# A change to a kernel

A Trainium2 kernel in Tile for eight cores. Each change is traced through the code before it is run; then its result is given, and at the end why.

## The inputs

From the reference program:

~~~python
D_MODEL = 1024
BATCH = 1
SEQ = 2048
DEPTH = 2
GRID_W = 64
CTX_LEN = 256
HEAD_DIM = 64
BLOCK_Q = 128
ROPE_THETA = 10000.0
EPS = 1e-6
NEG_INF = -1e30
A_HEADS = 8
A_KV_HEADS = 2
B_HEADS = 8
NA_ROWS = 8
NA_COLS = 16
C_HEADS = 4
D_HEADS = 8
D_KV_HEADS = 2
D_WINDOW = 128
MIX_EVEN = (A_HEADS + B_HEADS) * HEAD_DIM
MIX_ODD = C_HEADS * 2 * HEAD_DIM + D_HEADS * HEAD_DIM
EVEN_SPLITS = (A_HEADS * HEAD_DIM, A_KV_HEADS * HEAD_DIM, A_KV_HEADS * HEAD_DIM,
               B_HEADS * HEAD_DIM, B_HEADS * HEAD_DIM, B_HEADS * HEAD_DIM, MIX_EVEN)
ODD_SPLITS = (C_HEADS * 2 * HEAD_DIM, C_HEADS * 2 * HEAD_DIM, C_HEADS * 2 * HEAD_DIM,
              D_HEADS * HEAD_DIM, D_KV_HEADS * HEAD_DIM, D_KV_HEADS * HEAD_DIM, MIX_ODD)
IN_EVEN = sum(EVEN_SPLITS)
IN_ODD = sum(ODD_SPLITS)
N_EVEN = (DEPTH + 1) // 2
N_ODD = DEPTH // 2
SCALE = HEAD_DIM ** -0.5
kernel_name = 'hybrid_prefix_dit_block'
_drawn_inputs = setup_float32
def setup_float32(seed: int = 0) -> dict:
    key = jax.random.key(0)
    ks = jax.random.split(key, 17)
    f32 = jnp.float32
    def nrm(k, shape, s):
        return jax.random.normal(k, shape, f32) * s
    return {
        'x': nrm(ks[0], (BATCH, SEQ, D_MODEL), 1.0),
        'c': nrm(ks[1], (BATCH, D_MODEL), 1.0),
        'ctx': nrm(ks[2], (BATCH, CTX_LEN, D_MODEL), 1.0),
        'c_ctx': nrm(ks[3], (D_MODEL,), 1.0),
        'w_mod': nrm(ks[4], (DEPTH, D_MODEL, 3 * D_MODEL), 0.5 * D_MODEL ** -0.5),
        'b_mod': nrm(ks[5], (DEPTH, 3 * D_MODEL), 0.02),
        'w_in_even': nrm(ks[6], (N_EVEN, D_MODEL, IN_EVEN), D_MODEL ** -0.5),
        'w_out_even': nrm(ks[7], (N_EVEN, MIX_EVEN, D_MODEL), MIX_EVEN ** -0.5),
        'a_q_norm': 1.0 + nrm(ks[8], (N_EVEN, HEAD_DIM), 0.02),
        'a_k_norm': 1.0 + nrm(ks[9], (N_EVEN, HEAD_DIM), 0.02),
        'b_rpb': nrm(ks[10], (N_EVEN, B_HEADS, 2 * NA_ROWS - 1, 2 * NA_COLS - 1), 0.1),
        'w_in_odd': nrm(ks[11], (N_ODD, D_MODEL, IN_ODD), D_MODEL ** -0.5),
        'w_out_odd': nrm(ks[12], (N_ODD, MIX_ODD, D_MODEL), MIX_ODD ** -0.5),
        'c_lambda': nrm(ks[13], (N_ODD, 4, HEAD_DIM), 0.1),
        'c_subln': 1.0 + nrm(ks[14], (N_ODD, 2 * HEAD_DIM), 0.02),
        'd_sinks': nrm(ks[15], (N_ODD, D_HEADS), 0.5),
        'final_norm': 1.0 + nrm(ks[16], (D_MODEL,), 0.02),
    }
def setup_float32(seed=0):
    import zlib
    import numpy as np
    out = dict(_drawn_inputs(seed))
    spreads = {}
    factors = {'ctx': 3.459,
     'b_mod': 4.96,
     'a_q_norm': 8.0,
     'a_k_norm': 8.0,
     'b_rpb': 42.059,
     'c_lambda': 8.0,
     'c_subln': 37.469,
     'd_sinks': 64.0,
     'final_norm': 8.107}
    for name, (base, spread) in spreads.items():
        noise = np.random.default_rng([zlib.crc32(name.encode()), seed]).standard_normal(out[name].shape)
        drawn = base * np.exp(spread * noise) if base else spread * noise
        out[name] = jnp.asarray(drawn.astype(out[name].dtype))
    for name, factor in factors.items():
        out[name] = (out[name] * factor).astype(out[name].dtype)
    return out
def setup_inputs():
    return {k: jnp.asarray(v).astype(jnp.bfloat16) for k, v in setup_float32(0).items()}
~~~

## The kernel

This version passes the check below. Parts that the changes do not touch are left out, as marked.

~~~python
import numpy as np
import ml_dtypes
import concourse.bass as bass
from concourse import bass_isa, mybir
from concourse.kernels.custom_comms.mesh import tile_mesh_allgather_device, tile_mesh_alltoall_device
F32, BF = mybir.dt.float32, mybir.dt.bfloat16
AF = mybir.ActivationFunctionType
ALU = mybir.AluOpType
AX = mybir.AxisListType
RG = [list(range(8))]
NT = 288
EPS = 1e-6
# ... lines 13 to 34 left out
def _tables():
    p = np.arange(128)
    ident = np.eye(128)
    blk = (p[:, None] // 64 == p[None, :] // 64).astype(np.float32)
    perm = np.zeros((128, 128))
# ... lines 40 to 77 left out
    rope = np.zeros((8, 128, 2, NT), np.float32)
    for r in range(8):
        t = r * 256 + np.arange(256)
        row, col = (t // 64).astype(np.float32), (t % 64).astype(np.float32)
        for d in range(128):
            f = inv[d % 16]
            ang = (row if (d % 64) < 32 else col) * f
            rope[r, d, 0, :256] = np.cos(ang)
            rope[r, d, 1, :256] = np.sin(ang)
            rope[r, d, 0, 256:] = 1.0
# ... lines 88 to 90 left out
    return _bf(cst), _bf(m.reshape(128, -1)), rope, edge
def kernel(tc, ins, outs):
# ... lines 93 to 101 left out
    V, S, G, T = nc.vector, nc.scalar, nc.gpsimd, nc.tensor
    import contextlib
    with contextlib.ExitStack() as st:
        P1 = st.enter_context(tc.sbuf_pool(name="p1", bufs=1))
        PW = st.enter_context(tc.sbuf_pool(name="pw", bufs=1))
        P2 = st.enter_context(tc.sbuf_pool(name="p2", bufs=2))
# ... lines 108 to 114 left out
        def mm(o, l, r, start, stop):
            i = T.matmul(o, lhsT=l, rhs=r, start=start, stop=stop, skip_group_check=True)
            return tc.keep_in_program_order(i) if pin[0] else i
        def tr(o, i_, idn):
            i = T.transpose(o, i_, idn)
            return tc.keep_in_program_order(i) if pin[0] else i
        def s_tile():
            return PS.tile([128, 1024], F32, name="s_ps", tag="s")
        def a_tile():
            return PA.tile([128, 512], F32, name="a_ps", tag="a")
# ... lines 125 to 128 left out
        def body(safe):
            pin[0] = False
            def wload(src, c0, n, tag, after=None):
# ... lines 132 to 134 left out
                v = src.rearrange("(k p) n -> p k n", p=128)
# ... lines 136 to 158 left out
            rope = P1.tile([128, 2, NT], F32, name="rope")
            nc.sync.dma_start(out=rope[:], in_=rope_d[bass.ds(pid, 1)].rearrange("o p a t -> p (o a) t"))
            ident = cstT[:, 0:128]
            blk = cstT[:, 128:256]
            ones = cstT[:, 256:384]
            perm = cstT[:, 384:512]
# ... lines 165 to 168 left out
            eps = P1.tile([128, 1], F32, name="eps")
            G.memset(eps[:], EPS)
            scq = P1.tile([128, 1], F32, name="scq")
            G.memset(scq[0:64, :], 0.125)
            G.memset(scq[64:128, :], 1.0)
            mhalf = P1.tile([128, 8], F32, name="mhalf")
            G.memset(mhalf[:], -0.5)
            S.preload_act_table_set("natural_log_exp_and_others")
            rcs = P1.tile([128, 64], F32, name="rcs")
            G.memset(rcs[:], 1.0)
            shc = P1.tile([128, 1], F32, name="shc")
            G.memset(shc[:], -CD_SHIFT)
# ... lines 181 to 185 left out
            S.activation(out=ce[:], in_=cT[:, 0:16], func=AF.Exp, scale=-1.0)
            V.tensor_scalar(out=ce[:], in0=ce[:], scalar1=1.0, scalar2=None, op0=ALU.add)
# ... lines 188 to 191 left out
            for l in range(2):
                m_ = P1.tile([128, 8, 6], F32, name=f"mods{l}")
                mods.append(m_)
                modv.append(m_[:].rearrange("p r (j v) -> p (r j) v", j=3))
                sc1.append(P1.tile([128, 8, 2], F32, name=f"sc1{l}"))
            modms = [P1.tile([128, 3, 2], F32, name=f"modm{l}") for l in range(2)]
            def modulate(l):
                modm = modms[l]
                mp = a_tile()
                for j in range(3):
                    for k in range(8):
                        mm(mp[:, 2 * j:2 * j + 2], wm[l][:, k, 128 * j:128 * j + 128], sc_[:, :, k], j == 0 and k == 0, k == 7)
                V.tensor_tensor(out=modm[:], in0=mp[:, 0:6].rearrange("p (j v) -> p j v", j=3),
                                in1=cT[:, 16 + 3 * l:19 + 3 * l].unsqueeze(2).to_broadcast([128, 3, 2]), op=ALU.add)
                tile_mesh_allgather_device(tc, mods[l][:], modm[:].rearrange("p a b -> p (a b)"), "R p f -> S p R f", replica_groups=RG)
                V.tensor_scalar(out=sc1[l][:], in0=modv[l][:, 8:16], scalar1=1.0, scalar2=None, op0=ALU.add)
# ... lines 208 to 212 left out
            gq = P1.tile([128, 2], F32, name="gq")
            V.tensor_scalar(out=gq[:, 0:1], in0=gp_[:, 0:1], scalar1=0.125, scalar2=None, op0=ALU.mult)
            V.tensor_copy(out=gq[:, 1:2], in_=gp_[:, 1:2])
# ... lines 216 to 225 left out
            def hmod(u, l):
                h = P1.tile([128, 8, NT], BF, name=f"h{l}", tag="h")
                for k in range(8):
                    if k % 2:
                        S.activation(out=h[:, k, 0:256], in_=u[:, k, 0:256], func=AF.Identity, scale=sc1[l][:, k, 0:1], bias=modv[l][:, k, 0:1])
                    else:
                        V.tensor_scalar(out=h[:, k, 0:256], in0=u[:, k, 0:256], scalar1=sc1[l][:, k, 0:1], scalar2=modv[l][:, k, 0:1], op0=ALU.mult, op1=ALU.add)
                hc = P2.tile([128, 8, 32], F32, name="hc", tag="rs")
                V.tensor_tensor(out=hc[:], in0=u[:, :, 256:NT], in1=sc1[l][:, :, 1:2].to_broadcast([128, 8, 32]), op=ALU.mult)
                V.tensor_tensor(out=h[:, :, 256:NT], in0=hc[:], in1=modv[l][:, 0:8, 1:2].to_broadcast([128, 8, 32]), op=ALU.add)
                return h
            def sqk(src, k):
                sq = P2.tile([128, NT], BF, name="sq", tag="sq")
                if k % 2:
                    S.activation(out=sq[:], in_=src[:, k, :], func=AF.Square)
                else:
                    V.tensor_tensor(out=sq[:], in0=src[:, k, :], in1=src[:, k, :], op=ALU.mult)
                return sq
            def proj(lhs, rhs, n, dst, first=True):
                for k in range(8):
                    mm(dst, lhs(k), rhs(k), first and k == 0, k == 7)
            def proj2(w, ca, cb, h, n, dst):
                for k in range(8):
                    mm(dst[0:64, 0:n], w[:, k, ca:ca + 64], h[:, k, 0:n], k == 0, k == 7)
                    mm(dst[64:128, 0:n], w[:, k, cb:cb + 64], h[:, k, 0:n], k == 0, k == 7)
            ssp = a_tile()
            for k in range(8):
                sq = sqk(xT, k)
                mm(ssp[:, 0:NT], ones, sq[:], k == 0, k == 7)
            rs = P2.tile([128, NT], F32, name="rs", tag="rs")
            S.activation(out=rs[:], in_=ssp[:, 0:NT], func=AF.Ln, scale=1.0 / 1024, bias=eps[:])
            rsb = P2.tile([128, NT], BF, name="rsb", tag="rsb")
            S.activation(out=rsb[:], in_=rs[:], func=AF.Exp, scale=-0.5)
            u0 = P1.tile([128, 8, NT], BF, name="u0", tag="zT")
# ... lines 260 to 283 stand in the diff
            G.memset(aA[0:1, 288:576], 1.0)
            G.memset(aA[:, 576:UA], 1.0)
            qr = P1.tile([128, 4, NT], BF, name="qr", tag="qr")
            qaug = P1.tile([128, 8, NT], BF, name="qaug", tag="qaug")
            G.memset(qaug[:], 0.0)
            ps = s_tile()
            proj(lambda k: w_akv[:, k, 0:128], lambda k: h0[:, k, :], NT, ps[:, 0:NT])
            pv_ = s_tile()
# ... lines 292 to 298 stand in the diff
            V.tensor_tensor(out=aA[64:128, 288:576], in0=t1[64:128, :], in1=t2[64:128, :], op=ALU.mult)
            rA = P1.tile([128, 8, UA], BF, name="rA", tag="r0")
            w_bv = wload(we, 1792, 512, "x3a", aA[0:1, 0:1])
            zr = P1.tile([1, 560], BF, name="zr", tag="s0")
            G.memset(zr[:], 0.0)
# ... lines 304 to 311 left out
            nc.sync.dma_start(out=maskb[:], in_=mb_d[:, :].rearrange("p (v q) -> p v q", v=7))
            w_z0 = wload(we, 2304, 1024, "x2")
            rpl = P1.tile([128, 465], BF, name="rpl", tag="yT")
            nc.sync.dma_start(out=rpl[:], in_=ins["b_rpb"][0, 0].rearrange("a b -> (a b)").partition_broadcast(128))
            shb = P1.tile([128, 1], F32, name="shb")
# ... lines 317 to 332 stand in the diff
                    mx = P2.tile([128, 2, 5], F32, name="mx", tag="mx")
                    for ch in range(5):
                        n = 512 if ch < 4 else 256
                        pss = [a_tile(), a_tile()]
                        for s in range(2):
# ... lines 338 to 342 left out
                            mm(pss[s][:, 0:n], qr[r, hh, 128 * qt:128 * qt + 128], kk, True, True)
                        for s in range(2):
                            V.reduce_max(out=mx[:, s, ch:ch + 1], in_=pss[s][:, 0:n], axis=AX.X)
                        yield
                    V.tensor_reduce(out=mxn[:, :, hh, qt], in_=mx[:], axis=AX.X, op=ALU.max, negate=True)
                rp = a_tile()
                for qt in range(2):
                    mm(rp[64:65, 128 * qt:128 * qt + 128], mxn[:, 0, hh, qt:qt + 1], ident, qt == 0, True)
                    mm(rp[0:1, 128 * qt:128 * qt + 128], mxn[:, 1, hh, qt:qt + 1], ident, qt == 0, True)
                V.tensor_copy(out=qaug[64:65, hh, 0:256], in_=rp[64:65, 0:256])
                V.tensor_copy(out=qaug[0:1, 4 + hh, 0:256], in_=rp[0:1, 0:256])
                yield
            def chain(*gens):
                for g in gens:
                    yield from g
            def both(*gens):
                gens = list(gens)
                while gens:
                    for g in list(gens):
                        try:
                            yield next(g)
                        except StopIteration:
                            gens.remove(g)
            def weave(main, side, ratio):
                due = 0.0
                for _ in main:
                    due += ratio
                    while due >= 1.0:
                        due -= 1.0
                        next(side, None)
                drain(side)
            def drain(g):
                for _ in g:
                    pass
            aB = P1.tile([128, 8, UB], BF, name="aB", tag="r2")
            G.memset(aB[:, :, 288:UB], 1.0)
# ... lines 379 to 382 left out
            def bproj():
# ... lines 384 to 386 left out
                for h in range(0, 8, 2):
                    ps = s_tile()
                    for u in range(2):
                        proj2(w_bqk, 64 * (h + u), 512 + 64 * (h + u), h0, NT, ps[:, 512 * u:512 * u + 512])
                        yield
                    S.activation(out=tB[:, h:h + 2, :], in_=ps[:].rearrange("p (u e) -> p u e", u=2)[:, :, 0:NT], func=AF.Copy, scale=scq[:])
            def bproj2():
# ... lines 394 to 398 left out
                for w in range(3):
                    ps = s_tile()
                    proj(lambda k: h0w[:, k, w, :], lambda k: w_bv[:, k, :], 512, ps[:, 0:512])
                    S.copy(out=aB[:, :, 416 + 65 * w:416 + 65 * w + 64], in_=ps[:, 0:512].rearrange("p (h d) -> p h d", h=8))
                    yield
                vcp = s_tile()
                for h in range(8):
                    for k in range(8):
                        mm(vcp[0:64, 32 * h:32 * h + 32], w_bv[:, k, 64 * h:64 * h + 64], h0[:, k, 256:288], h == 0 and k == 0, k == 7)
                S.copy(out=aB[0:64, :, 611:643], in_=vcp[0:64, 0:256].rearrange("p (h q) -> p h q", h=8))
                tile_mesh_alltoall_device(tc, rB[:], aB[:], "R p S f -> S p R f", replica_groups=RG)
                modulate(1)
                yield
            def zgate(wz, h, n, z):
                for m in range(0, 8, 2):
                    ps = s_tile()
                    for u in range(2):
                        proj(lambda k: wz[:, k, 128 * (m + u):128 * (m + u) + 128], lambda k: h[:, k, 0:n], n, ps[:, 512 * u:512 * u + n])
                        yield
                    pv = ps[:].rearrange("p (u e) -> p u e", u=2)[:, :, 0:n]
                    th = P2.tile([128, 2, NT], BF, name="th", tag="th")
                    S.activation(out=th[:, :, 0:n], in_=pv, func=AF.Tanh, scale=0.5)
                    V.scalar_tensor_tensor(out=z[:, m:m + 2, 0:n], in0=th[:, :, 0:n], scalar=1.0, in1=pv, op0=ALU.add, op1=ALU.mult)
            zT = P1.tile([128, 8, NT], BF, name="zT0", tag="zT")
# ... lines 423 to 426 left out
            sB = P1.tile([128, 8, NT], BF, name="sB", tag="s0")
            yB = P1.tile([128, 8, NT], BF, name="yB", tag="r4")
            for vi, b in enumerate((0, 1, 2, 1, 2, 0, 1)):
                for w, (c0, n) in enumerate(GRP):
                    o = biasb[:, vi, GOFF[w]:GOFF[w] + 4 * n].rearrange("p (r c) -> p r c", r=4)
# ... lines 432 to 438 stand in the diff
                if dup:
                    V.tensor_tensor(out=on, in0=acc[:, :, 0:64].unsqueeze(2).to_broadcast([128, n, 2, 64]),
                                    in1=rc[:, 0:n].unsqueeze(2).unsqueeze(3).to_broadcast([128, n, 2, 64]), op=ALU.mult)
                else:
                    V.tensor_tensor(out=on, in0=acc[:, :, 0:64], in1=rc[:, 0:n].unsqueeze(2).to_broadcast([128, n, 64]), op=ALU.mult)
# ... lines 444 to 454 left out
            G.memset(vcB[:], 1.0)
# ... lines 456 to 459 left out
            class BStep:
                def __init__(self, p, j):
                    self.p, self.j = p, j
                    self.blocks = []
                    for u in range(2):
# ... lines 465 to 468 left out
                        self.blocks.append(lst[2 * j:2 * j + 2])
                    self.last = j == 2
                def psum(self):
                    sp = s_tile()
                    first = [True, True]
                    for u in range(2):
                        vs = [v for t, b, v in self.blocks[u] if t == "k"]
                        if vs:
                            mm(sp[:, 512 * u:512 * u + 256 * len(vs)], ident, biasb[:, vs[0]:vs[0] + len(vs), :], True, False)
                            first[u] = False
                    for z in range(2):
                        for w, (c0, m) in enumerate(GRP):
                            for u in range(2):
# ... lines 482 to 487 left out
                                mm(sp[:, o:o + 4 * m], kk, qq, first[u], True)
                                first[u] = False
                    return sp
                def stage(self, sp, sc):
                    for u in range(2):
                        n = 256 * len(self.blocks[u])
                        if n < 512:
                            G.memset(sc[:, 512 * u + n:512 * u + 512], -30000.0)
# ... lines 496 to 498 left out
                def scores(self):
# ... lines 500 to 502 left out
                    if n[0] == n[1]:
                        S.activation(out=pt[:].rearrange("p (u e) -> p u e", u=2)[:, :, 0:n[0]], in_=sp[:].rearrange("p (u e) -> p u e", u=2)[:, :, 0:n[0]], func=AF.Exp, bias=shb[:])
                    else:
                        for u in range(2):
                            if n[u]:
                                S.activation(out=pt[:, 512 * u:512 * u + n[u]], in_=sp[:, 512 * u:512 * u + n[u]], func=AF.Exp, bias=shb[:])
                def values(self):
# ... lines 510 to 512 left out
                    for z in range(2):
                        for u in range(2):
# ... lines 515 to 517 left out
                            for w in range(3):
                                o = 512 * u + 256 * z + POFF[w]
                                vv = rB[:, b, 416 + 65 * w:416 + 65 * w + 65] if t == "k" else vcB[:, b, :]
                                mm(acc[:, 195 * u + 65 * w:195 * u + 65 * w + 65], self.pt[:, o:o + 128], vv, self.j == 0 and u == 0 and z == 0 and w == 0, t == "x" and b == 1)
# ... lines 522 to 534 left out
            class BCtxStep:
                def psum(self):
                    sp = s_tile()
                    for g in range(2):
                        mm(sp[:, 256 * g:256 * g + 256], Kx[0][:, 128 * g:128 * g + 128], Qh[0][:, :, 256:288], g == 0, True)
                    return sp
                def stage(self, sp, sc):
                    G.memset(sc[:, 512:1024], -30000.0)
                    V.tensor_copy(out=sc[:, 0:512], in_=sp[:, 0:512])
                fold = (1, 4, 256)
                def scores(self):
                    sp = self.psum()
                    self.pt = PP.tile([128, 1024], BF, name="pc", tag="p")
                    S.activation(out=self.pt[:, 0:512], in_=sp[:, 0:512], func=AF.Exp, bias=shb[:])
                def values(self):
                    self.acc = c_tile()
                    for g in range(2):
                        for t in range(2):
                            mm(self.acc[:, 65 * t:65 * t + 65], self.pt[:, 256 * g + 128 * t:256 * g + 128 * t + 128], vcB[:, g, :], g == 0 and t == 0, g == 1)
# ... lines 554 to 557 left out
                def gate(self):
# ... lines 559 to 562 left out
                    tile_mesh_alltoall_device(tc, yB[:], sB[:], "R p S f -> S p R f", replica_groups=RG)
            vcA = P1.tile([128, 2, 2, 65], BF, name="vcA")
            G.memset(vcA[:], 1.0)
# ... lines 566 to 568 left out
            def aprep():
# ... lines 570 to 577 left out
                V.tensor_copy(out=qcx[:], in_=qr[:, :, 256:288])
                yield
# ... lines 580 to 589 left out
            class AStep:
                def __init__(self, s, h0_, k2):
                    self.s, self.h0, self.k2 = s, h0_, k2
                def scores(self):
                    hd = 4 * self.s + self.h0
                    sp = s_tile()
                    for kk in range(2):
                        mm(sp[:, 512 * kk:512 * kk + 512], kA(self.s, 2 * self.k2 + kk), qaug[:, hd:hd + 2, 0:256], True, True)
                    self.pt = PP.tile([128, 1024], BF, name="pt", tag="p")
                    S.activation(out=self.pt[:], in_=sp[:], func=AF.Exp)
                def values(self):
# ... lines 601 to 603 left out
                    for kk in range(2):
                        for i in range(4):
                            mm(acc[:, 65 * i:65 * i + 65], self.pt[:, 512 * kk + 128 * i:512 * kk + 128 * i + 128], vA(self.s, 2 * self.k2 + kk), self.k2 == 0 and kk == 0 and i == 0, self.k2 == 8 and kk == 1)
# ... lines 607 to 614 left out
                def gate(self):
# ... lines 616 to 619 left out
                    V.scalar_tensor_tensor(out=yT[:, m, 0:256], in0=tp[:, 0:256], scalar=0.5, in1=zT[:, m, 0:256], op0=ALU.mult, op1=ALU.mult)
            def acmax():
                mcx = P1.tile([128, 2], BF, name="mcx")
                for s in range(2):
                    r = slice(64 * s, 64 * s + 64)
                    pss = a_tile()
                    mm(pss[:, 0:256], qcx[r].rearrange("p a b -> p (a b)"), rA[r, :, 288 * s + 256:288 * s + 288], True, True)
                    V.tensor_reduce(out=mcx[:, s:s + 1], in_=pss[:, 0:256], axis=AX.X, op=ALU.max, negate=True)
                yield
                rp = a_tile()
                mm(rp[64:65, 0:128], mcx[:, 0:1], ident, True, True)
                mm(rp[0:1, 0:128], mcx[:, 1:2], ident, True, True)
                V.tensor_copy(out=qaug[64:65, 0:4, 256:288], in_=rp[64:65, 0:128].rearrange("p (h q) -> p h q", h=4))
                V.tensor_copy(out=qaug[0:1, 4:8, 256:288], in_=rp[0:1, 0:128].rearrange("p (h q) -> p h q", h=4))
                yield
            class ACtxStep:
                def scores(self):
                    sp = s_tile()
                    for s in range(2):
                        for g in range(2):
                            mm(sp[:, 256 * s + 128 * g:256 * s + 128 * g + 128], kA(s, 16 + g), qaug[:, 4 * s:4 * s + 4, 256:288], s == 0 and g == 0, True)
                    self.pt = PP.tile([128, 1024], BF, name="pt", tag="p")
                    S.activation(out=self.pt[:, 0:512], in_=sp[:, 0:512], func=AF.Exp)
                def values(self):
                    self.acc = c_tile()
                    for s in range(2):
                        for g in range(2):
                            mm(self.acc[:, 65 * s:65 * s + 65], self.pt[:, 256 * s + 128 * g:256 * s + 128 * g + 128], vA(s, 16 + g), s == 0 and g == 0, g == 1)
# ... lines 648 to 651 left out
                def gate(self):
# ... lines 653 to 655 left out
                    for s in range(2):
                        for par in range(2):
                            r = slice(64 * par, 64 * par + 64)
                            tv = tp[r, 128 * s:128 * s + 128].rearrange("p (t b q) -> p t b q", t=2, b=2)[:, :, par, :]
                            V.scalar_tensor_tensor(out=yT[r, 2 * s:2 * s + 2, 256:288], in0=tv, scalar=0.5, in1=zT[r, 2 * s:2 * s + 2, 256:288], op0=ALU.mult, op1=ALU.mult)
            def pipeline(steps, due, side=(), rate=0.0, lag=2):
                N, i, c = len(steps), 0, 0.0
                while i < N + lag or any(j >= i for j in due):
                    if i < N:
                        steps[i].scores()
                    for f in due.pop(i, []):
                        f()
                    c += rate
                    while c >= 1.0:
                        c -= 1.0
                        next(side, None)
                    if lag <= i < N + lag:
                        st_ = steps[i - lag]
                        if st_.values():
                            st_.normalise()
                            due.setdefault(i + 3, []).append(st_.gate)
                            if getattr(st_, "then", None):
                                st_.then(i, due)
                    i += 1
            def exact(groups, tags):
                for steps in groups:
# ... lines 682 to 684 left out
                    for st_ in steps:
                        st_.stage(st_.psum(), sc)
                        G.partition_all_reduce(red, sc, 128, bass_isa.ReduceOp.max)
# ... lines 688 to 699 left out
                    else:
# ... lines 701 to 705 left out
                        steps[-1].sink = P2.tile([1, 1024], BF, name="sink", tag="rs")
                        S.activation(out=steps[-1].sink[:], in_=red[0:1, :], func=AF.Exp)
                    for st_ in steps:
# ... lines 709 to 711 left out
                        S.activation(out=st_.pt[:], in_=sc, func=AF.Exp)
# ... lines 713 to 715 left out
            drain(bproj())
            pin[0] = True
            side = chain(aprep(), smax(0), smax(1))
            next(side)
            weave(chain(bproj2(), zgate(w_z0, h0, NT, zT)), side, 1.8)
# ... lines 721 to 728 left out
            while as1 or bs:
                if as1:
                    mix.append(as1.pop(0))
                if bs:
                    mix.append(bs.pop(0))
            side = chain(smax(2), smax(3), acmax())
            pipeline(mix, {}, side, 0.8)
            drain(side)
# ... lines 737 to 743 left out
            w_dq = wload(wo, 1536, 512, "x3a")
            w_cq = wload(wo, 0, 512, "x3b")
            w_z1 = wload(wo, 2304, 1024, "x4")
            for par in range(2):
                r = slice(64 * par, 64 * par + 64)
                V.scalar_tensor_tensor(out=yT[r, 4:8, :], in0=yB[r, :, :].rearrange("p (t b) q -> p t b q", b=2)[:, :, par, :], scalar=0.5, in1=zT[r, 4:8, :], op0=ALU.mult, op1=ALU.mult)
            x1T = xT
            ssn = a_tile()
            for m2 in range(4):
                ps = s_tile()
                for u in range(2):
                    m = 2 * m2 + u
                    proj(lambda k: w_o0[:, (k + 4) % 8, 128 * m:128 * m + 128], lambda k: yT[:, (k + 4) % 8, :], NT, ps[:, 512 * u:512 * u + NT])
                    for v, (a, b) in enumerate(((0, 256), (256, NT))):
                        V.scalar_tensor_tensor(out=x1T[:, m, a:b], in0=ps[:, 512 * u + a:512 * u + b], scalar=modv[0][:, 16 + m, v:v + 1], in1=xT[:, m, a:b], op0=ALU.mult, op1=ALU.add)
                    sq = sqk(x1T, m)
                    for t in range(3):
                        n = 128 if t < 2 else 32
                        mm(ssn[0:n, t:t + 1], sq[:, 128 * t:128 * t + n], ones[:, 0:1], m == 0 and t == 0, m == 7)
            rsd = P1.tile([128, 3], F32, name="rsd")
            G.memset(rsd[:], 1.0)
            V.tensor_scalar(out=rsd[:, 0:2], in0=ssn[:, 0:2], scalar1=1.0 / 1024, scalar2=EPS, op0=ALU.mult, op1=ALU.add)
            V.tensor_scalar(out=rsd[0:32, 2:3], in0=ssn[0:32, 2:3], scalar1=1.0 / 1024, scalar2=EPS, op0=ALU.mult, op1=ALU.add)
            G.tensor_tensor(out=rsd[:], in0=rsd[:], in1=mhalf[:, 0:3], op=ALU.pow)
            rbp = a_tile()
            for t in range(3):
# ... lines 770 to 772 left out
                mm(rbp[:, 128 * t:128 * t + n], ones[0:n, :], dg[0:n, 0:n], t == 0, True)
            rsb1 = P2.tile([128, NT], BF, name="rsb1", tag="rsb")
            S.copy(out=rsb1[:], in_=rbp[:, 0:NT])
            u1 = P1.tile([128, 8, NT], BF, name="u1", tag="zT")
            for k4 in range(4):
                V.tensor_tensor(out=u1[:, 2 * k4:2 * k4 + 2], in0=x1T[:, 2 * k4:2 * k4 + 2], in1=rsb1[:].unsqueeze(1).to_broadcast([128, 2, NT]), op=ALU.mult)
            h1 = hmod(u1, 1)
            w_o1 = wload(ins["w_out_odd"][0], 0, 1024, "x1")
            def rope1(ps, n, scl, dst):
                qn = P2.tile([128, NT], BF, name="qn", tag="qn")
                S.activation(out=qn[:, 0:n], in_=ps, func=AF.Copy, scale=scl)
                rt = a_tile()
                mm(rt[:, 0:n], perm, qn[:, 0:n], True, True)
                t1 = P2.tile([128, NT], BF, name="t1b", tag="t1")
                V.tensor_tensor(out=t1[:, 0:n], in0=qn[:, 0:n], in1=ropeb[:, 0, 0:n], op=ALU.mult)
                t2 = P2.tile([128, NT], BF, name="t2b", tag="t2")
                V.tensor_tensor(out=t2[:, 0:n], in0=rt[:, 0:n], in1=rope[:, 1, 0:n], op=ALU.mult)
                V.tensor_tensor(out=dst, in0=t1[:, 0:n], in1=t2[:, 0:n], op=ALU.add)
            ropeb = P1.tile([128, 1, NT], BF, name="ropeb")
            G.tensor_copy(out=ropeb[:, 0, :], in_=rope[:, 0, :])
            aD = P1.tile([128, UC], BF, name="aD")
            G.memset(aD[:, 288:UC], 1.0)
# ... lines 795 to 798 left out
            for h in range(4):
                G.memset(aC[h][:, 288:UC], 1.0)
            ps = s_tile()
            proj(lambda k: w_dkv[:, k, 0:128], lambda k: h1[:, k, :], NT, ps[:, 0:NT])
            pv_ = s_tile()
            for t in range(2):
                proj(lambda k: h1[:, k, 128 * t:128 * t + 128], lambda k: w_dkv[:, k, 128:256], 128, pv_[:, 128 * t:128 * t + 128], t == 0)
            proj(lambda k: w_dkv[:, k, 128:256], lambda k: h1[:, k, 256:288], 32, pv_[:, 512:544])
            rope1(ps[:, 0:NT], NT, 1.0, aD[:, 0:288])
            S.copy(out=aD[:, 288:548].rearrange("p (s e) -> p s e", s=4)[:, :, 0:64], in_=pv_[:, 0:256].rearrange("p (s d) -> p s d", s=4))
            S.copy(out=aD[:, 548:580], in_=pv_[:, 512:544])
            tile_mesh_allgather_device(tc, rD[:], aD[:], "R p f -> S p R f", replica_groups=RG)
            for t in range(2):
                ps = s_tile()
                proj(lambda k: h1[:, k, 128 * t:128 * t + 128], lambda k: w_ckv[:, k, 512:1024], 512, ps[:, 0:512])
                S.copy(out=aCt[:, :, 288 + 129 * t:288 + 129 * t + 128], in_=ps[:, 0:512].rearrange("p (h d) -> p h d", h=4))
            for h in range(4):
                ps = s_tile()
                proj(lambda k: w_ckv[:, k, 128 * h:128 * h + 128], lambda k: h1[:, k, :], NT, ps[:, 0:NT])
                proj(lambda k: w_ckv[:, k, 512 + 128 * h:640 + 128 * h], lambda k: h1[:, k, 256:288], 32, ps[:, 512:544])
# ... lines 819 to 834 stand in the diff
                    tp = jb_tile()
                    for k in range(4):
                        tr(tp[:, 128 * k:128 * k + 128], x1T[:, 4 * k4 + k, 128 * t:128 * t + 128], ident)
                    V.tensor_copy(out=x1n[:, t, 512 * k4:512 * k4 + 512], in_=tp[:, 0:512])
            ones32 = P1.tile([128, 128], F32, name="ones32")
            G.memset(ones32[:], 1.0)
            id32 = P1.tile([128, 128], F32, name="id32")
            G.tensor_copy(out=id32[:], in_=ident)
            gb = P1.tile([128, 1024], BF, name="gb", tag="bia")
            for m4 in range(2):
                gp = a_tile()
                for m in range(4):
                    dg = P2.tile([128, 128], F32, name="dg", tag="dg")
                    V.tensor_scalar(out=dg[:], in0=id32[:], scalar1=modv[1][:, 16 + 4 * m4 + m, 0:1], scalar2=None, op0=ALU.mult)
                    mm(gp[:, 128 * m:128 * m + 128], ones32[:], dg[:], m == 0, True)
# ... lines 850 to 856 stand in the diff
            nc.sync.dma_start(out=sbl[:], in_=ins["c_subln"][0, :].rearrange("(d o) -> d o", o=1))
            sublc = P1.tile([128, 1], F32, name="sublc")
            V.tensor_scalar(out=sublc[:], in0=sbl[:], scalar1=0.5 * (1.0 - LAM0), scalar2=None, op0=ALU.mult)
            lv = P1.tile([128, 4, 64], BF, name="lv")
            nc.sync.dma_start(out=lv[:].rearrange("p a b -> p (a b)"), in_=ins["c_lambda"][0].rearrange("a b -> (a b)").partition_broadcast(128))
# ... lines 862 to 865 left out
            S.activation(out=ls[:], in_=ls[:], func=AF.Exp)
            lam = P1.tile([128, 1], F32, name="lam")
            V.scalar_tensor_tensor(out=lam[:], in0=ls[:, 0:1], scalar=LAM0, in1=ls[:, 1:2], op0=ALU.add, op1=ALU.subtract)
# ... lines 869 to 873 left out
            S.activation(out=ske[:], in_=skm[:], func=AF.Exp)
            skf = P1.tile([128, 8], F32, name="skf")
            V.tensor_scalar(out=skf[:], in0=skb[:], scalar1=60.0 + CD_SHIFT, scalar2=60.0 + CD_SHIFT, op0=ALU.max, op1=ALU.subtract)
            S.activation(out=skf[:], in_=skf[:], func=AF.Exp, scale=-1.0)
# ... lines 878 to 894 left out
            G.memset(vD[:, 4:6, :], 1.0)
# ... lines 896 to 903 left out
            G.memset(vcC[:], 1.0)
            kxC = PW.tile([128, 4, 256], BF, name="kxC", tag="wc")
            fo = P1.tile([128, 2, 1026], BF, name="fo", tag="qaug")
            G.memset(fo[:, 1, 1024:1026], 0.0)
            fr = [PW.tile([128, 8, 1024 + 2 * t], BF, name=f"fr{t}", tag=("x2", "x4")[t]) for t in range(2)]
            ov = out[0].rearrange("(r t p) d -> t p r d", r=8, t=2)
            def cprep(h):
                V.tensor_copy(out=kxC[:, h, :].rearrange("p (a b) -> p a b", a=8), in_=rC[h][:, :, 256:288])
                for g in range(2):
                    tp = jb_tile()
                    vct = P2.tile([128, 4, 32], BF, name="vctC", tag="vctA")
                    V.tensor_copy(out=vct[:], in_=rC[h][:, 4 * g:4 * g + 4, 546:578])
                    tr(tp[:, 0:128], vct[:].rearrange("p a b -> p (a b)"), ident)
                    V.tensor_copy(out=vcC[:, h, g, 0:128], in_=tp[:, 0:128])
            class DStep:
                def __init__(self, b, z):
                    self.b, self.z = b, z
                def psum(self):
                    b, z = self.b, self.z
                    sp = s_tile()
                    for s in range(2):
                        r = slice(64 * s, 64 * s + 64)
                        kk = kD[r, b + z, :] if z < 3 else kxD[r, 4 * (z - 3):4 * (z - 3) + 4, :].rearrange("p a b -> p (a b)")
                        mm(sp[:, 512 * s:512 * s + 512], kk, qd[r, :, 128 * b:128 * b + 128], True, True)
# ... lines 928 to 932 left out
                def stage(self, sp, sc):
                    V.tensor_copy(out=sc[:], in_=sp[:])
                    if self.z in (0, 2):
# ... lines 936 to 938 left out
                        V.tensor_tensor(out=sv, in0=sv, in1=mk[:].unsqueeze(1).to_broadcast([128, 8, 128]), op=ALU.add)
                fold = None
                def scores(self):
                    sp = self.psum()
                    self.pt = pt = PP.tile([128, 1024], BF, name="ptd", tag="p")
                    S.activation(out=pt[:], in_=sp[:], func=AF.Exp, bias=shc[:])
# ... lines 945 to 947 left out
                def values(self):
# ... lines 949 to 951 left out
                    for s in range(2):
                        for i in range(4):
                            vv = vD[:, (b + z) if z < 3 else (z + 1), 65 * s:65 * s + 65]
                            mm(dacc[b][s][:, 65 * i:65 * i + 65], self.pt[:, 512 * s + 128 * i:512 * s + 128 * i + 128], vv, z == 0 and i == 0, z == 4 and not safe)
                    if safe and z == 4:
                        for h in range(8):
                            mm(dacc[b][h // 4][:, 65 * (h % 4) + 64:65 * (h % 4) + 65], self.sink[0:1, 128 * h:128 * h + 128], ones[0:1, 0:1], False, True)
                    return z == 4
                def normalise(self):
                    on = self.on = P2.tile([128, 8, 64], BF, name="onD", tag="on")
                    for s in range(2):
# ... lines 963 to 969 left out
                        else:
                            V.tensor_tensor(out=rc, in0=av[:, :, 64], in1=skf[:, sl], op=ALU.mult)
                            V.tensor_tensor(out=rc, in0=rc, in1=ske[:, sl], op=ALU.add)
# ... lines 973 to 977 left out
                def gate(self):
# ... lines 979 to 982 left out
                    V.scalar_tensor_tensor(out=yT1[:, 4:8, 128 * b:128 * b + 128], in0=tp[:, 0:512].rearrange("p (m q) -> p m q", m=4), scalar=0.5, in1=zT1[:, 4:8, 128 * b:128 * b + 128], op0=ALU.mult, op1=ALU.mult)
            class CStep:
                def __init__(self, qt, h, k0):
                    self.qt, self.h, self.k0, self.nk = qt, h, k0, min(4, 18 - k0)
                def psum(self):
                    h, qt = self.h, self.qt
                    sp = s_tile()
                    for kk in range(self.nk):
                        kt = self.k0 + kk
                        for m in range(2):
                            r = slice(64 * m, 64 * m + 64)
                            kv_ = rC[h][r, kt // 2, 128 * (kt % 2):128 * (kt % 2) + 128] if kt < 16 else kxC[r, h, 128 * (kt - 16):128 * (kt - 16) + 128]
                            mm(sp[:, 512 * m + 128 * kk:512 * m + 128 * kk + 128], kv_, qc[r, h, 128 * qt:128 * qt + 128], kk == 0, True)
                    return sp
                def stage(self, sp, sc):
                    n = 128 * self.nk
                    sv, pv = sc.rearrange("p (m e) -> p m e", m=2), sp[:].rearrange("p (m e) -> p m e", m=2)
                    if n < 512:
                        G.memset(sv[:, :, n:512], -30000.0)
                    V.tensor_copy(out=sv[:, :, 0:n], in_=pv[:, :, 0:n])
                fold = (2, 4, 128)
                def scores(self):
# ... lines 1005 to 1007 left out
                    S.activation(out=pt[:].rearrange("p (m e) -> p m e", m=2)[:, :, 0:n], in_=sp[:].rearrange("p (m e) -> p m e", m=2)[:, :, 0:n], func=AF.Exp, bias=shc[:])
                def values(self):
# ... lines 1010 to 1013 left out
                    for kk in range(self.nk):
                        kt = self.k0 + kk
                        vv = rC[h][:, kt // 2, 288 + 129 * (kt % 2):288 + 129 * (kt % 2) + 129] if kt < 16 else vcC[:, h, kt - 16, :]
                        for m in range(2):
                            mm(acc[:, 129 * m:129 * m + 129], self.pt[:, 512 * m + 128 * kk:512 * m + 128 * kk + 128], vv, kt == 0 and m == 0, kt == 17)
                    return self.k0 == 16
                def normalise(self):
# ... lines 1021 to 1031 left out
                    V.tensor_scalar(out=ssq[:], in0=ssq[:], scalar1=EPS, scalar2=None, op0=ALU.add)
                    G.tensor_tensor(out=ssq[:], in0=ssq[:], in1=mhalf[:, 0:1], op=ALU.pow)
                    yn = self.yn = P2.tile([128, 128], BF, name="yn", tag="yn")
                    V.tensor_scalar(out=yn[:], in0=yc[:], scalar1=ssq[:], scalar2=None, op0=ALU.mult)
                def gate(self):
# ... lines 1037 to 1039 left out
                    V.scalar_tensor_tensor(out=yT1[:, h, 128 * qt:128 * qt + 128], in0=tp[:, 0:128], scalar=sublc[:], in1=zT1[:, h, 128 * qt:128 * qt + 128], op0=ALU.mult, op1=ALU.mult)
            def finish(t):
                x2 = PW.tile([128, 1024], F32, name="x2", tag=("x3a", "x3b")[t])
                sq2 = P2.tile([128, 2], F32, name="sq2", tag="sq2")
                junk = P2.tile([128, 512], BF, name="junk", tag="rs")
                if t == 1 and not safe:
                    ok = P2.tile([128, 2], F32, name="ok", tag="ok")
                    V.tensor_reduce(out=ok[:, 0:1], in_=rcs[:], axis=AX.X, op=ALU.min)
                    V.tensor_reduce(out=ok[:, 1:2], in_=rcs[:], axis=AX.X, op=ALU.max)
                    V.tensor_scalar(out=ok[:, 0:1], in0=ok[:, 0:1], scalar1=RC_MIN, scalar2=None, op0=ALU.is_ge)
                    V.tensor_scalar(out=ok[:, 1:2], in0=ok[:, 1:2], scalar1=RC_MAX, scalar2=None, op0=ALU.is_le)
                    V.tensor_tensor(out=ok[:, 0:1], in0=ok[:, 0:1], in1=ok[:, 1:2], op=ALU.mult)
                    V.tensor_scalar(out=fo[:, 1, 1024:1025], in0=ok[:, 0:1], scalar1=-1.0, scalar2=1.0, op0=ALU.mult, op1=ALU.add)
                ps = [a_tile(), a_tile()]
# ... lines 1054 to 1060 stand in the diff
                    S.activation(out=junk[:], in_=x2[:, 512 * n:512 * n + 512], func=AF.Square, accum_out=sq2[:, n:n + 1])
                r2 = P2.tile([128, 1], F32, name="r2", tag="r2")
                V.tensor_tensor(out=r2[:], in0=sq2[:, 0:1], in1=sq2[:, 1:2], op=ALU.add)
                V.tensor_scalar(out=r2[:], in0=r2[:], scalar1=1.0 / 1024, scalar2=EPS, op0=ALU.mult, op1=ALU.add)
                G.tensor_tensor(out=r2[:], in0=r2[:], in1=mhalf[:, 0:1], op=ALU.pow)
                V.scalar_tensor_tensor(out=fo[:, t, 0:1024], in0=x2[:], scalar=r2[:], in1=fnb[:], op0=ALU.mult, op1=ALU.mult)
                tile_mesh_allgather_device(tc, fr[t][:], fo[:, t, 0:1024 + 2 * t], "R p f -> S p R f", replica_groups=RG)
                nc.sync.dma_start(out=ov[t], in_=fr[t][:, :, 0:1024])
                yield
# ... lines 1070 to 1081 stand in the diff
            if safe:
                for f in sorted(due):
                    due[f][0]()
                pin[0] = False
                exact([steps[0:5], steps[5:10]], ("x3a", "x3b"))
                for t in range(2):
                    exact([steps[10 + 20 * t + 5 * h:15 + 20 * t + 5 * h] for h in range(4)], ("x3a", "x3b"))
                    drain(fin[t])
            else:
                pipeline(steps, due)
            for g_ in fin:
                drain(g_)
# ... lines 1094 to 1097 left out
            fp = a_tile()
            mm(fp[0:1, 0:1], fl[:], ones[:, 0:1], True, True)
# ... lines 1100 to 1105 left out
~~~

## The check

Each version is built for the chip and then run in the instruction-level simulator with its race detector on. The run must end, and the outputs must be finite and agree with the reference within bounds. A version can fail by a data race, a semaphore race, a deadlock, NaN or inf, wrong values, a read of memory that it has not written, or a refusal by the build. The simulator fills memory that was never written with NaN and refuses most reads of bytes that still belong to an earlier tile. Tile gives a tile its slot at its first write; tiles of one tag take their slots in the order in which the code first writes them, while other ready work may be reordered; a deadlock over slots is found when the kernel is built.

## Change 1, to the kernel above

~~~diff
--- before.py
+++ after.py
@@ -260,24 +260,29 @@
             for k4 in range(4):
                 V.tensor_tensor(out=u0[:, 2 * k4:2 * k4 + 2], in0=xT[:, 2 * k4:2 * k4 + 2], in1=rsb[:].unsqueeze(1).to_broadcast([128, 2, NT]), op=ALU.mult)
             h0 = hmod(u0, 0)
-            def normrope(ps, g, e=G):
-                qg = P2.tile([128, NT], BF, name="qg", tag="qn")
-                V.tensor_scalar(out=qg[:], in0=ps, scalar1=gq[:, g:g + 1], scalar2=None, op0=ALU.mult)
-                sq = P2.tile([128, NT], BF, name="sqn", tag="sq")
-                S.activation(out=sq[:], in_=ps, func=AF.Square)
-                ss = a_tile()
-                mm(ss[:, 0:NT], blk, sq[:], True, True)
-                rs = P2.tile([128, NT], F32, name="rsn", tag="rs")
-                S.activation(out=rs[:], in_=ss[:, 0:NT], func=AF.Ln, scale=1.0 / 64, bias=eps[:])
-                S.activation(out=rs[:], in_=rs[:], func=AF.Exp, scale=-0.5)
-                rt = a_tile()
-                mm(rt[:, 0:NT], perm, qg[:], True, True)
-                t1 = P2.tile([128, NT], F32, name="t1", tag="t1")
-                e.tensor_tensor(out=t1[:], in0=qg[:], in1=rope[:, 0, :], op=ALU.mult)
-                t2 = P2.tile([128, NT], F32, name="t2", tag="t2")
-                V.tensor_tensor(out=t2[:], in0=rt[:, 0:NT], in1=rope[:, 1, :], op=ALU.mult)
-                V.tensor_tensor(out=t2[:], in0=t1[:], in1=t2[:], op=ALU.add)
-                return t2, rs
+            def normrope(pss, g, e=G):
+                R = range(len(pss))
+                qg = [P2.tile([128, NT], BF, name="qg", tag="qn") for _ in R]
+                sq = [P2.tile([128, NT], BF, name="sqn", tag="sq") for _ in R]
+                for i in R:
+                    S.activation(out=sq[i][:], in_=pss[i], func=AF.Square)
+                    V.tensor_scalar(out=qg[i][:], in0=pss[i], scalar1=gq[:, g:g + 1], scalar2=None, op0=ALU.mult)
+                ss, rt = [a_tile() for _ in R], [a_tile() for _ in R]
+                for i in R:
+                    mm(ss[i][:, 0:NT], blk, sq[i][:], True, True)
+                    mm(rt[i][:, 0:NT], perm, qg[i][:], True, True)
+                rs = [P2.tile([128, NT], F32, name="rsn", tag="rs") for _ in R]
+                t1 = [P2.tile([128, NT], F32, name="t1", tag="t1") for _ in R]
+                t2 = [P2.tile([128, NT], F32, name="t2", tag="t2") for _ in R]
+                for i in R:
+                    S.activation(out=rs[i][:], in_=ss[i][:, 0:NT], func=AF.Ln, scale=1.0 / 64, bias=eps[:])
+                    e.tensor_tensor(out=t1[i][:], in0=qg[i][:], in1=rope[:, 0, :], op=ALU.mult)
+                    V.tensor_tensor(out=t2[i][:], in0=rt[i][:, 0:NT], in1=rope[:, 1, :], op=ALU.mult)
+                for i in R:
+                    S.activation(out=rs[i][:], in_=rs[i][:], func=AF.Exp, scale=-0.5)
+                for i in R:
+                    V.tensor_tensor(out=t2[i][:], in0=t1[i][:], in1=t2[i][:], op=ALU.add)
+                return list(zip(t2, rs))
             aA = P1.tile([128, UA], BF, name="aA", tag="aA")
             G.memset(aA[:, 0:576], 0.0)
             G.memset(aA[64:65, 0:288], 1.0)
@@ -292,7 +297,7 @@
             for t in range(2):
                 proj(lambda k: h0[:, k, 128 * t:128 * t + 128], lambda k: w_akv[:, k, 128:256], 128, pv_[:, 128 * t:128 * t + 128], t == 0)
             proj(lambda k: w_akv[:, k, 128:256], lambda k: h0[:, k, 256:288], 32, pv_[:, 512:544])
-            t1, t2 = normrope(ps[:, 0:NT], 1, V)
+            ((t1, t2),) = normrope([ps[:, 0:NT]], 1, V)
             S.copy(out=aA[:, 576:836].rearrange("p (s e) -> p s e", s=4)[:, :, 0:64], in_=pv_[:, 0:256].rearrange("p (s d) -> p s d", s=4))
             S.copy(out=aA[:, 836:868], in_=pv_[:, 512:544])
             V.tensor_tensor(out=aA[0:64, 0:288], in0=t1[0:64, :], in1=t2[0:64, :], op=ALU.mult)
@@ -317,16 +322,19 @@
             V.tensor_reduce(out=shb[:], in_=rpl[:], axis=AX.X, op=ALU.max, negate=True)
             nc.sync.dma_start(out=wm[1][:], in_=ins["w_mod"][1].rearrange("(k p) n -> p k n", p=128))
             tile_mesh_allgather_device(tc, rA[:], aA[:], "R p f -> S p R f", replica_groups=RG)
+            qps = []
             for j2 in range(2):
                 ps = s_tile()
                 for j in range(2):
                     proj2(w_aq, 64 * (2 * j2 + j), 256 + 64 * (2 * j2 + j), h0, NT, ps[:, 512 * j:512 * j + 512])
+                qps.append(ps)
+            for j2 in range(2):
+                tt = normrope([qps[j2][:, 512 * jj:512 * jj + NT] for jj in range(2)], 0)
                 for jj in range(2):
-                    j = 2 * j2 + jj
-                    t1, t2 = normrope(ps[:, 512 * jj:512 * jj + NT], 0)
-                    V.tensor_tensor(out=qr[:, j, :], in0=t1[:], in1=t2[:], op=ALU.mult)
-                    G.tensor_copy(out=qaug[0:64, j, :], in_=qr[0:64, j, :])
-                    G.tensor_copy(out=qaug[64:128, 4 + j, :], in_=qr[64:128, j, :])
+                    V.tensor_tensor(out=qr[:, 2 * j2 + jj, :], in0=tt[jj][0][:], in1=tt[jj][1][:], op=ALU.mult)
+            for c in range(0, 4, 2):
+                G.tensor_copy(out=qaug[0:64, c:c + 2, :], in_=qr[0:64, c:c + 2, :])
+                G.tensor_copy(out=qaug[64:128, 4 + c:6 + c, :], in_=qr[64:128, c:c + 2, :])
             mxn = P1.tile([128, 2, 4, 2], BF, name="mxn")
             def smax(hh):
                 for qt in range(2):
@@ -432,7 +440,7 @@
                     base = rT[:]
                     xs, ts_ = 4 * b + 3, 31 - (c0 - WIN[w])
                     src = bass.AP(base.tensor, base.offset + xs * 32 + ts_, [list(base.ap[0]), [-32, 4], [-1, n]])
-                    G.tensor_tensor(out=o, in0=src, in1=o, op=ALU.add)
+                    tc.keep_in_program_order(G.tensor_tensor(out=o, in0=src, in1=o, op=ALU.add))
             def onorm(acc, n, on, dup, col=None):
                 rc = P2.tile([128, 6], F32, name="rc", tag="rc") if col is None else rcs[:, col:col + n]
                 V.reciprocal(out=rc[:, 0:n], in_=acc[:, :, 64])
@@ -819,16 +827,6 @@
                 rope1(ps[:, 0:NT], NT, 1.0, aC[h][:, 0:288])
                 S.copy(out=aC[h][:, 546:578], in_=ps[:, 512:544])
                 tile_mesh_allgather_device(tc, rC[h][:], aC[h], "R p f -> S p R f", replica_groups=RG)
-            qd = P1.tile([128, 4, 256], BF, name="qd", tag="qr")
-            qc = P1.tile([128, 4, 256], BF, name="qc")
-            for j in range(4):
-                ps = s_tile()
-                proj2(w_dq, 64 * j, 256 + 64 * j, h1, 256, ps[:, 0:512])
-                proj(lambda k: w_cq[:, k, 128 * j:128 * j + 128], lambda k: h1[:, k, 0:256], 256, ps[:, 512:768])
-                rope1(ps[:, 0:256], 256, 0.125, qd[:, j, :])
-                rope1(ps[:, 512:768], 256, 0.125, qc[:, j, :])
-            zT1 = P1.tile([128, 8, NT], BF, name="zT1", tag="zT")
-            drain(zgate(w_z1, h1, 256, zT1))
             x1n = P1.tile([128, 2, 1024], BF, name="x1n", tag="s0")
             for t in range(2):
                 for k4 in range(2):
@@ -850,7 +848,17 @@
                 V.tensor_copy(out=gb[:, 512 * m4:512 * m4 + 512], in_=gp[:])
             wog = w_o1
             for k in range(8):
-                tc.keep_in_program_order(G.tensor_tensor(out=wog[:, k, :], in0=w_o1[:, k, :], in1=gb[:], op=ALU.mult))
+                V.tensor_tensor(out=wog[:, k, :], in0=w_o1[:, k, :], in1=gb[:], op=ALU.mult)
+            qd = P1.tile([128, 4, 256], BF, name="qd", tag="qr")
+            qc = P1.tile([128, 4, 256], BF, name="qc")
+            for j in range(4):
+                ps = s_tile()
+                proj2(w_dq, 64 * j, 256 + 64 * j, h1, 256, ps[:, 0:512])
+                proj(lambda k: w_cq[:, k, 128 * j:128 * j + 128], lambda k: h1[:, k, 0:256], 256, ps[:, 512:768])
+                rope1(ps[:, 0:256], 256, 0.125, qd[:, j, :])
+                rope1(ps[:, 512:768], 256, 0.125, qc[:, j, :])
+            zT1 = P1.tile([128, 8, NT], BF, name="zT1", tag="zT")
+            drain(zgate(w_z1, h1, 256, zT1))
             fnb = P1.tile([128, 1024], BF, name="fnb", tag="aA")
             nc.sync.dma_start(out=fnb[:], in_=ins["final_norm"][:].partition_broadcast(128))
             sbl = P1.tile([128, 1], BF, name="sbl")
@@ -1054,7 +1062,9 @@
                 for k in (4, 5, 6, 7, 0, 1, 2, 3):
                     for n in range(2):
                         mm(ps[n][:, 0:512], yT1[:, k, 128 * t:128 * t + 128], wog[:, k, 512 * n:512 * n + 512], k == 4, k == 3)
-                    if k % 2:
+                    if k in (5, 7, 1):
+                        yield
+                    if k == 2:
                         yield
                 for n in range(2):
                     V.tensor_tensor(out=x2[:, 512 * n:512 * n + 512], in0=ps[n][:, 0:512], in1=x1n[:, t, 512 * n:512 * n + 512], op=ALU.add)
@@ -1070,12 +1080,13 @@
             dacc, cacc = {}, {}
             steps = [DStep(b, z) for b in range(2) for z in range(5)]
             steps += [CStep(qt, h, k0) for qt in range(2) for h in range(4) for k0 in range(0, 18, 4)]
-            due = {2 + 2 * h: [lambda h=h: cprep(h)] for h in range(4)}
+            due = {11 + 5 * h: [lambda h=h: cprep(h)] for h in range(4)}
             pin[0] = True
             fin = [finish(t) for t in range(2)]
             def then(i, due, t):
-                for j in range(5):
-                    due.setdefault(i + 3 + j, []).append(lambda: next(fin[t], None))
+                for j in range(4):
+                    due.setdefault(i + j, []).append(lambda: next(fin[t], None))
+                due.setdefault(i + 5, []).append(lambda: next(fin[t], None))
             for st_ in steps:
                 if isinstance(st_, CStep) and st_.h == 3 and st_.k0 == 16:
                     st_.then = lambda i, due, t=st_.qt: then(i, due, t)
~~~

### Trace

1. Hunks in order.
 - `normrope` takes a list of PSUM slices. Tags qn, sq, rs, t1, t2 in P2 (bufs=2), up to four `a_tile()`.
 - Key call: `((t1, t2),) = normrope([ps[:, 0:NT]], 1, V)`.
 - Query part: two `s_tile()` in `qps`, pairs through `normrope`, `qaug` copies two heads at a time.
 - Bias add on Pool gets `tc.keep_in_program_order`.
 - `qd`, `qc`, `zT1` move behind x1n, gb and wog. The `wog` multiply moves from Pool to Vector and loses its pin.
 - `finish` yields after k = 5, 7, 1, 2 in place of 5, 7, 1, 3.
 - `cprep(h)` moves from iteration 2+2h to 11+5h. `then` schedules `finish` at i+0..i+3 and i+5, in place of i+3..i+7.

2. Does the paired `normrope` run out of slots? Each P2 tag holds two tiles, and a pair needs exactly two of each. The next pair's `qg[0]` waits for `mm(rt[0]...)` and `e.tensor_tensor(out=t1[0]...)` of the first pair, both traced earlier. The a tiles are first written as ss0, rt0, ss1, rt1. With only two slots, ss1 and rt1 wait for slots freed by the Ln that reads ss0 and the t2 multiply that reads rt0. Those sit on ScalarE and VectorE and need nothing from ss1 or rt1. `pin[0]` is False here. No cycle.

3. Values of the pair: the function returns `list(zip(t2, rs))`. For the keys, `t1` is t2[0] and `t2` is rs[0], multiplied into aA as before. For the queries, `tt[jj][0]` times `tt[jj][1]` lands in `qr[:, 2*j2+jj, :]`, so indices 0,1 then 2,3. In `qps[j2]` slice jj starts at column 512*jj, one 2 KiB bank each, and `proj2` wrote the same place. Square on ScalarE and `tensor_scalar` on VectorE read the same bank; the Trainium skill (PSUM page) says such a pair collides if it coincides, and Tile serialises a same-bank pair of two engines within a tensor. It closes there.

4. `qaug` copies: c=0 fills heads 0,1 on partitions 0-63 and heads 4,5 on 64-127; c=2 fills 2,3 and 6,7. Source and destination are [64, 2, 288] in SBUF, legal for Pool. Row 64 of heads 0-3 and row 0 of heads 4-7 are left to `smax` and `acmax`, as before.

5. Moved block: does `qd` or `zT1` lose an input? They read h1, w_dq, w_cq, w_z1, ropeb, perm and rope, all made above the new place. x1n (tag s0) reads x1T and ident, and gb reads modv, id32 and ones32. The `wog` multiply has both inputs on partitions 0-127 in SBUF, so VectorE sees one start quadrant. `finish` reads wog much later as a traced dependency. Closed.

6. `cprep(h)` at 11+5h: its kxC and vcC first serve the step with k0=16 of qt=0, at index 10+5h+4 = 14+5h. `scores()` runs there at i=14+5h, three iterations after `cprep`. For h=3: cprep at 26, scores at 29. In the safe branch `for f in sorted(due): due[f][0]()` still calls all four. Closed.

7. `finish` by hand, order 4,5,6,7,0,1,2,3. Call 1 allocates the two a tiles and runs k=4,5; call 2 runs 6,7; call 3 runs 0,1; call 4 runs 2 and yields; call 5 runs 3, then the adds that read `ps`, the norm, the all-gather. So five calls are needed before the two a tiles are released.

8. Are five calls made? In `pipeline`, iteration i does `for f in due.pop(i, []): f()` and only afterwards reaches `st_.values()` and `st_.then(i, due)`. The new loop `for j in range(4): due.setdefault(i + j, [])` puts its first entry under key i, which has already been popped. Then `i += 1`, and `any(j >= i for j in due)` ignores the stale key. That entry never runs. There are four calls: i+1, i+2, i+3, i+5.

9. Numbers for qt=0: the last step is index 29, its values come at i=31. Key 31 is lost. Calls at 32 (k 4,5), 33 (6,7), 34 (0,1), 36 (k=2, yields). `fin[0]` stops with k=3 outstanding and both a tiles live. Nothing calls it again until `for g_ in fin: drain(g_)` after the pipeline.
 For qt=1: last step 49, values at 51; calls at 52, 53, 54, 56. At 52, `fin[1]` first writes its own two a tiles.

10. Data side: head 3's gate is appended to key i+3 = 34 and k=3 is read only in the drain; head 2's gate ran at 29, before k=2 at 36. No early read of yT1; the arithmetic would be right.

11. Slot side: when `fin[1]` writes k=4, two a slots belong to `fin[0]`. They are freed only by `V.tensor_tensor(out=x2[...], in0=ps[n]...)` of `fin[0]`, which needs its k=3 matmuls. These are traced after the pipeline, hence after all of `fin[1]`'s matmuls for k=4..2. Is PE free to take them earlier? `pin[0] = True` stands before `fin = [...]`, and `mm` then returns `tc.keep_in_program_order(i)`. So the k=3 matmul of `fin[0]` must follow `fin[1]`'s k=4 matmul, which waits for a slot that only the former releases. That is a cycle unless tag "a" has four free slots.

12. Can tag "a" have four? The pool lines are left out. PSUM has eight banks; an s tile [128,1024] F32 takes two. Two s tiles take four banks. `DStep` keeps two accumulators live in `dacc[b]`, and `CStep` one. If these have their own pool, two banks remain for "a", the two that `finish` itself needs. Four a slots would require one s slot only, or accumulators sharing "a". In the sharing case the C accumulator is released at `normalise` in iteration 51, so four could just suffice, unless head 3's gate transpose at 54 also draws on them. Those lines are not printed, so this residue stays open.

13. A second pressure of the same kind: head 3's gate at i+3 now falls while `finish` holds its tiles from i+1, where earlier the gate ran first at i+3. If its `tp` is an a tile out of two, the pinned transpose waits as well. Its allocation is left out; the finding of step 11 does not need it.

14. The pinned bias add on Pool follows trace order, reads `rT` and biasb, and nothing traced later is needed by it. Closed.

15. Weighing: the batching, the moved block and the `cprep` timing hold. The entry under the already popped key is certain, and it leaves `fin[0]` holding two PSUM slots while the pinned `fin[1]` asks for two more. With the likely two a slots this is a cycle over slots on every schedule, found at the build. Only an unusually wide "a" pool would let it through, with right values. Forecast: deadlock.

Verdict before the run: it deadlocks (chance of passing: 14 in 100).

### Result

The version deadlocked.

~~~text
concourse.bass_interp.DeadlockException: Deadlock detected!
Tile jb_ps_4005 (needed by I-4006, InstMatmult from kernel.py::119) is waiting for a slot of tag 'a' of pool 'pa' (bufs=4); all of that tag's slots are held by a_ps_3586, a_ps_3587, a_ps_3995, a_ps_3996.
If the tiles on a line above must be live at the same time, raise bufs= for their tag or give some of them another tag.
Core 0, ins I-4007, InstTensorScalarPtr from kernel.py::1048 deadlocked waiting for instruction I-4006, InstMatmult from kernel.py::119 to complete in instruction I-4007
Core 0, ins I-4008, InstMatmult from kernel.py::116 deadlocked waiting for instruction I-4006, InstMatmult from kernel.py::119 to start in instruction I-4008
Core 0, ins I-4009, InstMatmult from kernel.py::116 deadlocked waiting for instruction I-4008, InstMatmult from kernel.py::116 to start in instruction I-4009
Core 0, ins I-4010, InstMatmult from kernel.py::116 deadlocked waiting for instruction I-4008, InstMatmult from kernel.py::116 to start in instruction I-4010
Core 0, ins I-4013, InstMatmult from kernel.py::116 deadlocked waiting for instruction I-4011, InstMatmult from /opt
~~~

## Trying a fix

Step 8 found the popped key and step 9 its timetable. Steps 12 and 13 fit bufs=4: a_ps_3586 and a_ps_3587 are likely fin[0]'s, a_ps_3995 and a_ps_3996 fin[1]'s, and jb_ps_4005 (I-4006) is likely head 3's gate transpose, read at line 1048. Five live keys are needed.

~~~diff
--- before.py
+++ after.py
@@ -1086,5 +1086,5 @@
             def then(i, due, t):
                 for j in range(4):
-                    due.setdefault(i + j, []).append(lambda: next(fin[t], None))
+                    due.setdefault(i + 1 + j, []).append(lambda: next(fin[t], None))
                 due.setdefault(i + 5, []).append(lambda: next(fin[t], None))
             for st_ in steps:
~~~

The five calls fall at 32 to 36 and at 52 to 56, so fin[0] frees both tiles before fin[1] starts. At 34 its two tiles, the next C accumulator and the gate's tile make four, which bufs=4 just holds if they all share tag a. The gate at i+3 stands before k=3 at i+5. Left-out allocations, and races in the moved block that the deadlock hid, remain the risk. Chance of passing: 88 in 100.

The patched version passed the check.

The run confirms that five calls on live keys let the build finish and the outputs agree; the patched version was not run on a chip. It cures the fault and adds no order beyond the missing call. It gives up only the start at i, which never ran; against the calls that did run, the k=2 section moves from i+5 to i+4. "Five live keys are needed" is false: five calls are, and two may share a key. Line 1048, with the eight lines that the change adds above it, is the printed last line of `CStep.gate`, and the message gives the waiting tile tag a. That the C accumulator shares the tag was a guess at left-out lines.

## Why change 1 failed

The rule is in the code: `pipeline` pops the list of iteration i before it reaches `st_.then(i, due)`, so only later keys are still called. Before the change the keys were i+3 to i+7, all later, one for each section of `finish`. The first generator therefore gave back its pair before the second began, and the pinned transpose of the last gate found a slot. After the change `fin[0]` keeps its pair until the drain, and the pinned k=3 matmuls that would free it are traced behind that transpose.

On a chip. The build stops while the instructions are being ordered, so no program exists and nothing reaches a chip.

The trace in hindsight. The forecast was right. Step 8 decided it, with steps 7 and 9: four calls for five sections.

Step 15 is wrong in "With the likely two a slots": the message gives four. Too loose there: "Only an unusually wide "a" pool would let it through"; the four slots that step 11 asked for did not. Step 13's "the finding of step 11 does not need it" is false with four slots: the message shows two pairs of `a_ps` tiles held, and the instruction that waits needs a `jb_ps` tile.

Steps 11 to 13 rested on left-out pool lines. Step 12 had named the true residue, "unless head 3's gate transpose at 54 also draws on them"; the message bears it out. Step 13's pressure stands in the patched version too: the gate at i+3 likely takes one more of the four slots while `finish` holds two.

To carry over. When a change moves the scheduled calls of a generator, count its sections against the calls that still run, and check whether a key equal to the current iteration has already been popped. Then count the slots a half-finished generator holds when the next one, and any pinned write to a tile of the same tag, is traced.
